# A change to a kernel

A Trainium2 kernel in raw Bass. Each change is traced through the code before it is run; then its result is given, and at the end why.

## The inputs

From the reference program:

~~~python
D_MODEL = 1024
BATCH = 1
SEQ = 512
DEPTH = 1
D_FF = 2816
A_WIDTH = 512
A_GROUPS = 8
A_GROUP_DIM = A_WIDTH // A_GROUPS
CHUNK = 128
B_HEADS = 8
B_QK_DIM = 64
B_V_DIM = 2 * B_QK_DIM
B_WIDTH = B_HEADS * B_V_DIM
ROPE_THETA = 500000.0
ROT_DIM = B_QK_DIM // 4
Q_BLOCK = 128
NORM_EPS = 1e-6
LN_EPS = 1e-5
COL_SIZES = (D_MODEL, D_MODEL, 2 * A_WIDTH,
             B_HEADS * 2 * B_QK_DIM, B_HEADS * 2 * B_QK_DIM, B_WIDTH)
IN_COLS = sum(COL_SIZES)
COL_SPLITS = tuple(int(c) for c in np.cumsum(COL_SIZES)[:-1])
_first_inputs = first_inputs
_narrow_inputs = first_inputs
D_SSM = 512
SSM_GROUP = 16
N_SSM_GROUPS = D_SSM // SSM_GROUP
SSM_STATE = 64
D_ATTN = D_MODEL - D_SSM
HEAD_DIM = 64
N_Q_HEADS = D_ATTN // HEAD_DIM
N_KV_HEADS = 2
Q_PER_KV = N_Q_HEADS // N_KV_HEADS
KV_DIM = N_KV_HEADS * HEAD_DIM
D_IN = D_SSM + D_ATTN + 2 * KV_DIM
WINDOW = 128
BLOCK = 128
N_BUCKETS = 32
MAX_DISTANCE = 128
CONV_WIDTH = 3
N_MOD = 6
EPS = 1e-6
NEG_INF = -1e30
def setup_inputs(seed=0):
    out = dict(first_inputs(seed))
    for name, value in second_inputs(seed + 1).items():
        if name != "x":
            out[name + "_2"] = value
    return out
def setup_inputs(seed=0):
    import zlib
    import numpy as np
    out = dict(_drawn_inputs(seed))
    spreads = {}
    factors = {'a_ln_gain': 4.415,
     'a_ln_bias': 4.485,
     'b_lambda_q1': 53.12,
     'norm1_w_2': 4.799,
     'lam_re_2': 64.0,
     'lam_im_2': 38.496,
     'log_dt_2': 45.56,
     'ssm_b_re_2': 48.976,
     'ssm_b_im_2': 52.64,
     'ssm_c_re_2': 53.52,
     'ssm_c_im_2': 51.296,
     'b_glu_2': 8.0,
     'q_norm_w_2': 8.0,
     'k_norm_w_2': 8.0,
     'sinks_2': 189.535,
     'out_norm_ssm_2': 6.604,
     'out_norm_attn_2': 6.439,
     'norm2_w_2': 4.353,
     'conv_b_2': 8.0}
    for name, (base, spread) in spreads.items():
        noise = np.random.default_rng([zlib.crc32(name.encode()), seed]).standard_normal(out[name].shape)
        drawn = base * np.exp(spread * noise) if base else spread * noise
        out[name] = jnp.asarray(drawn.astype(out[name].dtype))
    for name, factor in factors.items():
        out[name] = (out[name] * factor).astype(out[name].dtype)
    return out
~~~

## The kernel

This version passes the check below. Parts that the changes do not touch are left out, as marked.

~~~python
import itertools
import math
from contextlib import ExitStack
import numpy as np
import concourse.bass as bass
from concourse import mybir
F32 = mybir.dt.float32
F32R = mybir.dt.float32r
BF16 = mybir.dt.bfloat16
I32 = mybir.dt.int32
ALU = mybir.AluOpType
ACT = mybir.ActivationFunctionType
AX = mybir.AxisListType
P = 128
T = 512
TB = T // P
D = 1024
KD = D // P
FF = 2816
KF = FF // P
# ... lines 21 to 23 left out
QK = 64
ROT = 8
LAM_INIT = 0.8 - 0.6 * math.exp(-0.3 * 0)
EPS = 1e-6
# ... lines 28 to 35 left out
PANEL = 2048
PC = 256
DOWN_K = ((0, 6), (6, 6), (12, 5), (17, 5))
GU_STEPS = FF // PC
BESIDE = KF - 6
BESIDE_STEPS = BESIDE // 2
MOD_GROUPS = 6 * D // T
MOD_SLOTS = 4
MOD_STEPS = KD + 2
CHUNK = 8
NC = T // CHUNK
# ... lines 47 to 51 left out
PHASES = {"ffn1": ((0, 1, True, None), (1, BESIDE_STEPS - 1, True, None), (BESIDE_STEPS - 1, BESIDE_STEPS, True, None), (BESIDE_STEPS, GU_STEPS, False, None)),
          "ffn2": (*((i, i + 1, i < MOD_END, i) for i in range(BESIDE_STEPS)), (BESIDE_STEPS, GU_STEPS, False, None))}
MOD_STOP = {"ffn1": BESIDE_STEPS, "ffn2": MOD_END}
MOD_AT = {"ffn1": 0, "ffn2": BESIDE_STEPS}
DOWN_PANELS = 16
# ... lines 57 to 59 left out
BASE = {"ffn1": 0}
# ... lines 61 to 74 left out
ROWS = {}
# ... lines 76 to 89 left out
        self.engine, self.semaphore, self.n = engine, semaphore, 0
# ... lines 91 to 94 left out
def build(nc, inp, rel_onehot, out):
# ... lines 96 to 103 left out
    with ExitStack() as ctx:
# ... lines 105 to 107 left out
        def S(name):
            if name not in sems:
                sems[name] = ctx.enter_context(nc.semaphore(name))
            return sems[name]
        B = [ctx.enter_context(nc.psum_tensor(f"bank{i}", [P, T], F32)) for i in range(8)]
        ident = sb("ident", [P, P])
        ones = sb("ones", [P, P])
# ... lines 115 to 118 left out
        stat = sb("stat", [P, 96])
# ... lines 120 to 124 left out
        mod = sb("mod", [P, 48])
        gain1 = sb("gain1", [P, 2 * KD])
        gain2 = sb("gain2", [P, 2, KD])
# ... lines 128 to 135 left out
        w_raw = [sb(f"w_raw{i}", [P, PANEL]) for i in range(2)]
        w_hi = [sb(f"w_hi{i}", [P, PANEL], F32R) for i in range(2)]
        w_lo = [sb(f"w_lo{i}", [P, PANEL], F32R) for i in range(2)]
        tmp = sb("tmp", [P, 6, T])
        rstd = sb("rstd", [P, T])
# ... lines 141 to 158 left out
        h_hi, h_lo, tz, ca_out = overlay(
            2 * KD,
            (0, "h_hi", [P, KD, T], F32R), (KD, "h_lo", [P, KD, T], F32R),
            (0, "tz", [P, NS, 2, P], F32), (KD, "ca_out", [P, NS, 2, P], F32),
        )
# ... lines 164 to 210 left out
        SW_UNITS = [(b, n) for b in range(TB) for n in range(NKV)]
# ... lines 212 to 225 left out
        def out2_bank(t):
            return B[(0, 1, 2, 3, 4, 6, 5, 0)[t]]
        def sum_bank(name):
            return B[5 if name == "ps" else 7]
        def sw_cols(first, u):
            return stat[:, first + 4 * (u % 2):first + 4 * (u % 2) + 4]
        sb("shared_area", [P, 2 * KF * T])
        def used(n, quarters=4):
            return 4 * n + quarters
        def panel(buf, n, k, c):
# ... lines 236 to 259 stand in the diff
            return extra is not None and extra >= MOD_END
        def down_bank(name, t):
            return B[(4 if name == "ffn3" else 0) + t % 4]
        def bank_of(t):
# ... lines 264 to 270 left out
        PART = {name: (MIX + first, panels, outs) for name, first, panels, outs in MIX_PARTS}
# ... lines 272 to 280 left out
        def beside_done(u):
# ... lines 282 to 284 left out
            at, made = 0, []
# ... lines 286 to 298 left out
        eps_col, half_pi_col, ln_eps_col = (small[:, i:i + 1] for i in (20, 21, 22))
        eps_width_col = {T: EPS * T, D: EPS * D}
# ... lines 301 to 406 left out
        def _(pool):
# ... lines 408 to 451 left out
            def norm(name, before):
                tiles, direct = NORM_PARTS[name]
                for k in range(tiles - direct):
                    wait_x(pool, before, k)
                    done(pool.tensor_tensor(tmp[:, min(k, 1), :], x[:, k, :], x[:, k, :], ALU.mult))
                    if k:
                        ins = pool.tensor_tensor(tmp[:, 0, :], tmp[:, 0, :], tmp[:, 1, :], ALU.add)
                        if k < tiles - direct - 1:
                            done(ins)
                ins.then_inc(S("norm_added"), 1)
# ... lines 462 to 496 left out
                pool.wait_ge(S(f"pair_stored{r}"), 128 * 4)
            for t in range(2):
                for a in range(CHUNK):
# ... lines 500 to 510 stand in the diff
            def split(n, i=None):
                if i is None:
                    if n >= END:
                        return
                    i = n
                    act.wait_ge(S(f"w_landed{i % 2}"), 16 * (n // 2 + 1))
                    if n >= 2:
                        act.wait_ge(S("pe_done"), used(n - 2))
                else:
                    act.wait_ge(S(f"w_landed{i % 2}"), (n - (i % 2)) * 8 + 16)
                    act.wait_ge(S("pe_done"), (n - 2) * 4 + 4)
                act.copy(w_hi[i % 2][:], w_raw[i % 2][:]).then_inc(S("w_hi_done"), 1)
            def norm_squares(name, tiles, ready, between={}):
                count, direct = NORM_PARTS[name]
                for d in range(direct):
                    if d in between:
                        split(between[d])
                    ready(act, count - direct + d)
                    if d >= 2:
                        act.wait_ge(S("norm_summed"), NORM_SUM[name] + d - 1)
                    act.activation(tmp[:, 2 + d % 2, :], tiles[:, count - direct + d, :], ACT.Square).then_inc(S("norm_sq"), 1)
            def norm_root(name, width=D):
                act.wait_ge(S("norm_summed"), sums_of(name))
                act.activation(rstd[:], sum_bank(name)[:], ACT.Abs_reciprocal_sqrt, scale=1.0 / width, bias=eps_col).then_inc(S("norm_root"), 1)
            def norm_cast(name, hi=h_hi, shift=None, ks=None):
                for k in range(NORM_PARTS[name][0]) if ks is None else ks:
                    act.wait_ge(S("norm_h"), NORM_H[name] + k + 1)
                    source = tmp[:, 2 + k % 4, :]
                    if shift is None:
# ... lines 540 to 550 stand in the diff
                    act.activation(h_hi[:, k, :], x[:, k, :], ACT.Identity, scale=gain(k)).then_inc(S("norm_hi"), 1)
            def turned_angles(angles, sines):
                act.activation(sines, angles, ACT.Sin, scale=-TWO_PI).then_inc(S("rot_made"), 1)
                done(act.activation(angles, angles, ACT.Abs))
                act.activation(angles, angles, ACT.Sin, scale=-TWO_PI, bias=half_pi_col).then_inc(S("rot_made"), 1)
# ... lines 556 to 580 left out
            def swiglu(name):
                base = BASE[name]
# ... lines 583 to 640 left out
            def tokens(name, evacuate):
                n = PART[name][0]
                split(n + 2)
                for b in range(TB):
                    if b == TB - 1:
                        split(n + 3)
                    act.wait_ge(S("pe_done"), used(n + 1, b + 1))
                    evacuate(b)
            def features(name, evacuate):
                n, panels, _ = PART[name]
                for i in range(panels):
                    for t in range(2):
                        if t == 1:
                            split(n + i + 2)
                        act.wait_ge(S("pe_done"), used(n + i, 2 * t + 2))
                        evacuate(2 * i + t)
# ... lines 657 to 686 left out
            def values(g):
                def moved(b):
                    act.activation(vtok[:, b, g * T:(g + 1) * T], B[b][:], ACT.Identity, scale=token_roots[:, b:b + 1]).then_inc(S("v_out"), 1)
                    if (g, b) == (1, 1):
                        turned(3)
                tokens(f"v{g}", moved)
# ... lines 693 to 756 left out
            def parts(name, evacuate=None):
                n, panels, outs = PART[name]
# ... lines 759 to 764 left out
            def m_hi_out(t):
                act.wait_ge(S("m_h"), t + 1)
                act.copy(m_hi[:, t, :], tmp[:, t % 4, :]).then_inc(S("m_hi_out"), 1)
            parts("b_proj", m_hi_out)
            parts("w_out", lambda t: scaled_hi("n2", "mixer", lambda k: col("ffn2_norm", k), (t, )))
            norm_squares("n2", x, lambda eng, k: wait_x(eng, "mixer", k))
            split(BASE["ffn2"] + 1)
            norm_root("n2")
# ... lines 773 to 779 stand in the diff
                act.wait_ge(S("pe_done"), used(n + 1, b + 1))
                act.copy(q2_raw[:, b, :], B[b][:]).then_inc(S("q2_out"), 1)
                act.activation(q_sq[:, b, :], B[b][:], ACT.Square).then_inc(S("q2_out"), 1)
            act.wait_ge(S("qk2_ssq"), 1)
            act.activation(stat[:, 0:32], stat[:, 0:32], ACT.Sqrt, scale=1.0 / QK, bias=eps_col).then_inc(S("qk2_root"), 1)
# ... lines 785 to 894 left out
            for k in range(4):
                act.wait_ge(S("glu_out"), k + 1)
                act.activation(ys_sq[:, k, :], ys[:, k, :], ACT.Square).then_inc(S("ys_squared"), 1)
            split(PART["glu"][0] + 2)
            norm_root("ps", T)
            norm_cast("ps", h_hi[:, 0:4])
# ... lines 901 to 907 stand in the diff
                    split(i * 2 + (base + 2 + half), base + half)
                    for t in range(2):
                        act.wait_ge(S("pe_done"), i * 8 + (4 * base + 4 * half + 2 * t + 2))
                        act.wait_ge(S("hid"), i * 2 + (HID["ffn3"] + t + 1))
                        act.activation(tmp[:, 2 * half + t, :], B[2 * half + t][:], ACT.Identity,
                                       scale=col_at("conv_w_2:2", i * 2, KF * half + t),
                                       bias=col_at("conv_b_2", i * 2, KF * half + t)).then_inc(S("ffn3_own"), 1)
# ... lines 915 to 925 left out
        def _(dve):
            done = Steps(dve, S("dve_done"))
            def split(n, i=None):
                if i is None:
                    if n >= END:
                        return
                    i = n
                dve.wait_ge(S("w_hi_done"), n + 1)
                if not isinstance(n, int) or n:
                    dve.wait_ge(S("w_split"), n)
                s = i % 2
                dve.tensor_tensor(w_lo[s][:], w_raw[s][:], w_hi[s][:].bitcast(F32), ALU.subtract).then_inc(S("w_split"), 1)
# ... lines 938 to 944 stand in the diff
                if name == "nm":
                    ins.then_inc(S("rows_made"), 1)
                    dve.wait_ge(S("rows_made"), 3)
                else:
                    done(ins)
# ... lines 950 to 952 left out
                    dve.scalar_tensor_tensor(h_lo[:, k, :], x[:, k, :], gain(k), h_hi[:, k, :].bitcast(F32), ALU.mult, ALU.subtract)                        .then_inc(S("norm_split"), 1)
            def norm(name, tiles, gain, shift=None, hi=None, lo=None, width=D, panel=None, between={}):
                hi, lo = (h_hi, h_lo) if hi is None else (hi, lo)
                count, at = NORM_PARTS[name][0], NORM[name]
                refined_root(name, width)
                for k in range(count + 1):
# ... lines 959 to 967 left out
                    if k:
                        dve.wait_ge(S("norm_hi"), at + k)
                        h, hi_k = tmp[:, 2 + (k - 1) % 4, :], hi[:, k - 1, :].bitcast(F32)
                        if shift is None:
                            ins = dve.tensor_tensor(lo[:, k - 1, :], h, hi_k, ALU.subtract)
# ... lines 973 to 978 stand in the diff
                                  hid_hi[:, bass.ds(i * 2 + t, 1), :].bitcast(F32), ALU.subtract).then_inc(S("hid_split"), 1)
            def turns(angles, n, times, first, count):
                fh_b, fl_b = (s5[:, row, first:first + count].unsqueeze(2).to_broadcast([P, count, times.shape[1]]) for row in (13, 14))
# ... lines 982 to 1088 left out
            def swiglu(name):
                base = BASE[name]
                setup = (s5_matrices, s5_first_angles, s5_second_angles, s5_powers)
                for start, stop, mods, extra in PHASES[name]:
# ... lines 1093 to 1130 left out
                    if extra in range(MOD_END):
                        setup[extra]()
                first = 4 * MOD_AT[name]
                last_col = 4 * groups
                dve.wait_ge(S("rows_t"), 2 * list(PHASES).index(name) + 5)
# ... lines 1136 to 1145 stand in the diff
                            if name != "ffn3":
                                product = tmp[:, 4 + k % 2, :]
                                done(dve.tensor_tensor(product, down_bank(name, k)[:], rstd[:], ALU.mult))
                            dve.scalar_tensor_tensor(x[:, k, :], product, factor(k), x[:, k, :], ALU.mult, ALU.add).then_inc(S(name + "_x"), 1)
                    if c < DOWN_PANELS - 1:
# ... lines 1151 to 1156 left out
            dve.sem_inc(S("hid_split"), 2)
            dve.sem_inc(S("gate_scaled"), 2)
            for name in ("ffn1", "ffn2", "ffn3"):
                dve.sem_inc(S(name + "_x"), 4)
# ... lines 1161 to 1418 left out
            n, panels, _ = PART["b_proj"]
# ... lines 1420 to 1432 left out
            n, panels, _ = PART["w_out"]
# ... lines 1434 to 1440 left out
            split(BASE["ffn2"] + 1)
            swiglu("ffn2")
            down("ffn2", lambda k: 0.5)
            dve.wait_ge(S("mod_made"), 2)
# ... lines 1445 to 1451 stand in the diff
                cosine, sine = rotc[:, 0, own], rotc[:, 1, own]
                t = [scan_t[:, i] for i in range(4)]
                dve.wait_ge(S("bu"), half + 1)
# ... lines 1455 to 1468 left out
                for part, (first, second, op) in enumerate(((cosine, sine, ALU.subtract), (sine, cosine, ALU.add))):
                    done(dve.tensor_tensor(t[0], t[1], first, ALU.mult))
                    done(dve.tensor_tensor(t[2], t[3], second, ALU.mult))
                    ins = dve.tensor_tensor(state[:, part, own, 1:NC], t[0][:, :, 0:NC - 1], t[2][:, :, 0:NC - 1], op)
# ... lines 1473 to 1478 left out
            for b in range(TB):
                dve.wait_ge(S("q2_out"), 2 * b + 2)
                ins = dve.tensor_reduce(stat[:, 8 * b:8 * b + 8], q_sq[:, b, :].rearrange("p (h d) -> p h d", d=QK), AX.X, ALU.add)
# ... lines 1482 to 1515 left out
            def sw_scale(u):
                lo = P if SW_UNITS[u][0] == 0 else 0
# ... lines 1518 to 1544 left out
            def gated(t):
                dve.wait_ge(S("glu_gate"), t + 1)
                dve.tensor_tensor(ys[:, t, :], ys[:, t, :], gate[:, t, :], ALU.mult).then_inc(S("glu_out"), 1)
            gated(0)
            norm("pa", yat, lambda k: col("out_norm_attn_2", k), hi=h_hi[:, 4:8], lo=h_lo[:, 4:8], width=T,
                 between={0: lambda: gated(1), 1: lambda: gated(2), 3: lambda: gated(3)})
            split(PART["glu"][0] + 2)
# ... lines 1552 to 1564 stand in the diff
                    split(i * 2 + (base + 2 + half), base + half)
                    for t in range(2):
                        up, y = B[2 * half + t], tmp[:, 2 * half + t, :]
                        dve.wait_ge(S("ffn3_own"), i * 4 + (2 * half + t + 1))
# ... lines 1569 to 1584 left out
        def _(pe):
# ... lines 1586 to 1589 left out
            def feature_terms(n, k, c, at, hi, lo, wait=None, k0=0):
                wh, wl = panel(w_hi, n, k, c), panel(w_lo, n, k, c)
                for i in range(k):
                    if wait:
                        wait(i)
                    yield wh[:, i, at:at + P], hi[:, k0 + i, :]
                    yield wh[:, i, at:at + P], lo[:, k0 + i, :]
                    yield wl[:, i, at:at + P], hi[:, k0 + i, :]
            def block_of(h, b):
                return h[:, b * P:(b + 1) * P]
            def chunk_steps(h, b):
                return h[:, b::TB]
            def token_terms(n, k, c, b, hi, lo, k0=0, own=block_of):
                wh, wl = panel(w_hi, n, k, c), panel(w_lo, n, k, c)
# ... lines 1604 to 1607 left out
            def stream(out_ap, terms, total, first=True, last=True):
                for i, (stationary, moving) in enumerate(terms):
                    mm = pe.matmul(out_ap, stationary, moving, start=first and i == 0, stop=last and i == total - 1)
                return mm
            def norm(name, only=None):
                tiles, direct = NORM_PARTS[name]
# ... lines 1614 to 1616 left out
                for d in range(direct) if only is None else only:
# ... lines 1618 to 1623 left out
                    elif name == "ps":
                        pe.wait_ge(S("ys_squared"), d + 1)
                        square = ys_sq[:, d, :]
                    else:
                        pe.wait_ge(S("norm_sq"), NORM_SQ[name] + d + 1)
# ... lines 1629 to 1634 stand in the diff
                return lambda k: pe.wait_ge(S("norm_hi"), NORM[name] + k + 1)
            def by_k(n, banks, hi, lo, wait=None, ks=range(KD), first=0, last=KD - 1, wait_hi=None):
                wh, wl = panel(w_hi, n, KD, PC), panel(w_lo, n, KD, PC)
                for k in ks:
                    if wait_hi:
                        wait_hi(k)
                    for part, terms in enumerate((((wh, hi), (wl, hi)), ((wh, lo),))):
                        if wait and part == (1 if wait_hi else 0):
                            wait(k)
                        for t, bank in enumerate(banks):
                            at = slice(t * P, (t + 1) * P)
                            for i, (w, h) in enumerate(terms):
                                mm = pe.matmul(bank[:], w[:, k, at], h[:, k, :], start=k == first and part == 0 and i == 0,
                                               stop=k == last and part == 1)
                            if k == last and part == 1:
                                mm.then_inc(S("pe_done"), 2)
            def first_gate(n, banks, h_name, between):
                wh, wl = panel(w_hi, n, KD, PC), panel(w_lo, n, KD, PC)
# ... lines 1653 to 1659 left out
                pe.wait_ge(S("w_split"), n + 1)
                for k in range(KD):
                    for t, bank in enumerate(banks):
                        mm = pe.matmul(bank[:], wl[:, k, t * P:(t + 1) * P], h_hi[:, k, :], start=False, stop=k == KD - 1)
                        if k == KD - 1:
# ... lines 1665 to 1671 stand in the diff
                                first_gate(base, [B[0], B[1]], h_name, sums)
# ... lines 1673 to 1681 stand in the diff
                                mm = pe.matmul(B[6][0:8, :], row_of[:], part[:],
                                               start=start == 0 and part is mod_hi, stop=stop == MOD_STOP[name] and part is mod_lo)
                            mm.then_inc(S("mod_acc_free"), 1)
                        if paired(extra):
# ... lines 1686 to 1698 left out
            def chunk_pair(i, r):
# ... lines 1700 to 1702 left out
                for s in range(2):
                    for part in range(2):
                        at = (2 * s + part) * P
# ... lines 1706 to 1708 left out
                for s in range(2):
                    st = 2 * pair(i, r) + s
                    at = 2 * P * r + P * s
                    for part in range(2):
                        for half in range(2):
                            own, dst = slice(64 * half, 64 * half + 64), slice(64 * half, 64 * half + SG)
                            mm = pe.matmul(B[5][dst, at:at + P], bb[own, part, st, :], ca[own, r, part, s, 0:P],
                                           start=part == 0, stop=part == 1)
                mm.then_inc(S("pair_pe"), 1)
            def down(name):
# ... lines 1719 to 1738 stand in the diff
            pe.sem_inc(S("mod_acc_free"), 1)
            pe.wait_ge(S("pool_done"), 1)
            idle_products(8, ones[:])
# ... lines 1742 to 1768 left out
            def tokens(name, before, first=None, own=block_of, between=None, inside=None, bank=lambda b: B[b]):
                n = PART[name][0]
                for half in range(2):
                    pe.wait_ge(S("w_split"), n + half + 1)
                    wh, wl = panel(w_hi, n + half, 4, T), panel(w_lo, n + half, 4, T)
# ... lines 1774 to 1785 left out
                    for b in range(TB):
                        if half == 0 and before:
                            pe.wait_ge(S(before[0]), before[1] - 3 + b)
                        if first and b == 0:
                            pe.wait_ge(S("norm_split"), NORM[first] + KD)
                        mm = stream(bank(b)[:], token_terms(n + half, 4, T, b, h_hi, h_lo, 4 * half, own), 12, half == 0, half == 1)
                        if half:
                            mm.then_inc(S("pe_done"), 1)
                            if inside and b == 1:
# ... lines 1795 to 1803 stand in the diff
                    if t >= 4:
                        pe.wait_ge(S(evac), t - 3)
                    elif before:
                        pe.wait_ge(S(before[0]), before[1] - 3 + t)
                    k, c = (4, T) if outs // panels == 4 else (KD, PC)
                    stream(bank(t)[:], feature_terms(n + i, k, c, per * P, hi, lo, wait if t == start else None), 3 * k)\
                        .then_inc(S("pe_done"), 4 // (outs // panels))
# ... lines 1811 to 1907 left out
            def values(u):
                h, i = UNITS[u]
                s = u % 2
                pe.wait_ge(S("at_t_out"), u + 1)
                if u:
                    pe.wait_ge(S("at_o"), u)
                products(B[7][:, 0:P], [(aT[:, s, j * P:(j + 1) * P], vtok[:, j, h * P:(h + 1) * P])
                                            for j in range(i + 1)]).then_inc(S("at_pv"), 1)
# ... lines 1916 to 1936 left out
            for i in range(2):
                pe.wait_ge(S("w_split"), n + i + 1)
                by_k(n + i, [B[2 * i], B[2 * i + 1]], yb_hi, yb_lo, (lambda k: pe.wait_ge(S("yb_split"), k + 1)) if i == 0 else None)
            features("b_proj", "b_proj_out", None, yb_hi, yb_lo, start=4)
            features("w_out", "mixer_x", ("b_proj_out", 8), m_hi, m_lo, lambda k: pe.wait_ge(S("m_split"), k + 1))
            wait_x(pe, "mixer", 5)
# ... lines 1943 to 1951 stand in the diff
                pe.wait_ge(S("q2_out"), 2 * b + 2)
                stream(B[b][:, 0:PC], token_terms(n, KD, PC, b, h_hi, h_lo), 3 * KD).then_inc(S("pe_done"), 1)
            def u2_products():
# ... lines 1955 to 2146 left out
            def out2(i, name, ks):
                pe.wait_ge(S("w_split"), n + i + 1)
                by_k(n + i, [out2_bank(2 * i), out2_bank(2 * i + 1)], h_hi, h_lo,
                     lambda k: pe.wait_ge(S("norm_split"), NORM[name] + k % 4 + 1), ks, first=4, last=3)
            out2(0, "pa", (4, 5, 6, 7))
            norm("ps")
# ... lines 2153 to 2161 stand in the diff
                for half in range(2):
                    wait_x(pe, "ffn3", 4 * half + 3)
                    if b >= 2:
                        pe.wait_ge(S(f"out_turned{half}"), b - 1)
# ... lines 2166 to 2202 left out
~~~

## The check

Each version is built for the chip and then run in the instruction-level simulator with its race detector on. The run must end, and the outputs must be finite and agree with the reference within bounds. A version can fail by a data race, a semaphore race, a deadlock, NaN or inf, wrong values, a read of memory that it has not written, or a refusal by the build. The simulator fills memory that was never written with NaN and refuses most reads of bytes that still belong to an earlier tile.

## Change 1, to the kernel above

~~~diff
--- before.py
+++ after.py
@@ -236,24 +236,37 @@
             return buf[n % 2][:, :k * c].rearrange("p (k c) -> p k c", k=k)
         X_OF = {"start": ("x_turned", 2), "ffn1": ("ffn1_x", 5), "mixer": ("mixer_x", 1), "ffn2": ("ffn2_x", 5),
                 "mix2": ("mix2_x", 1), "ffn3": ("ffn3_x", 5)}
+        HALF = [slice(c * T // 2, (c + 1) * T // 2) for c in range(2)]
+        IN_HALVES = {"ffn2": 2, "mix2": 1}
+        ITEMS = {"p1": [(k, c) for ks in (range(4), range(4, KD)) for c in range(2) for k in ks],
+                 "p2": [(k, c) for c in range(2) for k in range(KD)]}
+        HALF_SUMS = 3
+        HALF_SQ = {"p1": 4, "p2": 3}
         NORM_PARTS = {"n1": (KD, KD), "nm": (KD, 2), "n2": (KD, 2), "p1": (KD, 2), "pa": (4, 4), "ps": (4, 4), "p2": (KD, 2)}
         NORMS = list(NORM_PARTS)
         LATE = ("n1", "nm", "n2")
-        NORM, NORM_SQ, NORM_SUM, NORM_H = {}, {}, {}, {}
+        NORM, NORM_SQ, NORM_SUM, NORM_H, NORM_ROOT = {}, {}, {}, {}, {}
         for name in NORMS:
-            before = [NORM_PARTS[b] for b in NORMS[:len(NORM)]]
-            NORM[name] = sum(tiles for tiles, _ in before)
-            NORM_SQ[name] = sum(NORM_PARTS[b][1] for b in NORMS[:len(NORM) - 1] if b not in ("n1", "pa", "ps"))
-            NORM_H[name] = sum(NORM_PARTS[b][0] for b in NORMS[:len(NORM) - 1] if b not in LATE)
-            NORM_SUM[name] = sum(direct + (direct < tiles) for tiles, direct in before)
+            earlier = NORMS[:len(NORM)]
+            made = {b: len(ITEMS[b]) if b in ITEMS else NORM_PARTS[b][0] for b in earlier}
+            NORM[name] = sum(made.values())
+            NORM_SQ[name] = sum(HALF_SQ.get(b, NORM_PARTS[b][1]) for b in earlier if b not in ("n1", "pa", "ps"))
+            NORM_H[name] = sum(made[b] for b in earlier if b not in LATE)
+            NORM_SUM[name] = sum(2 * HALF_SUMS if b in ITEMS else NORM_PARTS[b][1] + (NORM_PARTS[b][1] < NORM_PARTS[b][0]) for b in earlier)
+            NORM_ROOT[name] = sum(2 if b in ITEMS else 1 for b in earlier)
         ADDED = [name for name in NORMS if NORM_PARTS[name][1] < NORM_PARTS[name][0]]
         def sums_of(name):
             tiles, direct = NORM_PARTS[name]
             return NORM_SUM[name] + direct + (direct < tiles)
         HID = {"ffn1": 0, "ffn2": KF, "ffn3": 2 * KF}
-        def wait_x(eng, stage, k):
+        def wait_x(eng, stage, k, c=1):
             name, first = X_OF[stage]
-            eng.wait_ge(S(name), first + k)
+            tiles = IN_HALVES.get(stage, 0)
+            eng.wait_ge(S(name), first + k + (tiles * c if k >= KD - tiles else 0))
+        def last_bank(k):
+            return B[4 + k % 2]
+        def slot(s):
+            return tmp[:, 2 + (s // 2 + 2) % 4, HALF[s % 2]]
         def pair(i, r):
             return 2 * (i - MOD_END) + r
         def paired(extra):
@@ -500,11 +513,18 @@
                     late, b = divmod(a, TB)
                     at = 64 * t + SG * b
                     pool.dma_start(kernels_dram[at:at + SG, :, late, :], tz_dram[:, :, t, 2 * P * a:2 * P * a + P]).then_inc(S("kernels_stored"), 16)
+            def low_part(n):
+                pool.wait_ge(S("w_hi_done"), n + 1)
+                pool.wait_ge(S("w_split"), n)
+                pool.tensor_tensor(w_lo[n % 2][:], w_raw[n % 2][:], w_hi[n % 2][:].bitcast(F32), ALU.subtract).then_inc(S("w_split"), 1)
             norm("p1", "ffn2")
+            low_part(BASE["mix2"])
+            low_part(BASE["mix2"] + 1)
             wait_x(pool, "ffn2", KD - 1)
             pool.wait_ge(S("band_stored"), 16 * BESIDE_STEPS)
             pool.dma_start(bias[:], bass.AP(band_dram, P - 1, [[BAND - 1, P], [P * BAND, NQ], [1, 2 * P]])).then_inc(S("bias_landed"), 16)
             norm("p2", "mix2")
+            low_part(BASE["ffn3"] + 1)
         @block.scalar
         def _(act):
             done = Steps(act, S("act_done"))
@@ -540,11 +560,18 @@
                         act.copy(hi[:, k, :], source).then_inc(S("norm_hi"), 1)
                     else:
                         act.activation(hi[:, k, :], source, ACT.Identity, bias=shift(k)).then_inc(S("norm_hi"), 1)
-            def norm(name, tiles, ready, shift=None, panel=None, between={}):
-                norm_squares(name, tiles, ready, between)
-                norm_root(name)
-                split(panel)
-                norm_cast(name, shift=shift)
+            def half_square(before, k, halves):
+                wait_x(act, before, k, halves[-1])
+                at = slice(HALF[halves[0]].start, HALF[halves[-1]].stop)
+                act.activation(tmp[:, 2 + k % 2, at], x[:, k, at], ACT.Square).then_inc(S("norm_sq"), 1)
+            def half_root(name, c):
+                act.wait_ge(S("norm_summed"), NORM_SUM[name] + HALF_SUMS * (c + 1))
+                act.activation(rstd[:, HALF[c]], sum_bank(name)[:, HALF[c]], ACT.Abs_reciprocal_sqrt, scale=1.0 / D, bias=eps_col).then_inc(S("norm_root"), 1)
+            def half_cast(name, shift, items):
+                for s in items:
+                    k, c = ITEMS[name][s]
+                    act.wait_ge(S("norm_h"), NORM_H[name] + s + 1)
+                    act.activation(h_hi[:, k, HALF[c]], slot(s), ACT.Identity, bias=shift(k)).then_inc(S("norm_hi"), 1)
             def scaled_hi(name, before, gain, ks):
                 for k in ks:
                     wait_x(act, before, k)
@@ -773,7 +800,18 @@
             swiglu("ffn2")
             down("ffn2")
             act.wait_ge(S("mod_made"), 2)
-            norm("p1", x, lambda eng, k: wait_x(eng, "ffn2", k), panel=BASE["mix2"] + 1, shift=lambda k: mod[:, k:k + 1])
+            done(act.activation(stat[:, 95:96], eps_col, ACT.Abs_reciprocal_sqrt))
+            shift1 = lambda k: mod[:, k:k + 1]
+            half_square("ffn2", 6, (0, ))
+            half_square("ffn2", 7, (0, ))
+            half_root("p1", 0)
+            half_cast("p1", shift1, (0, 1))
+            split(BASE["mix2"] + 1)
+            half_square("ffn2", 6, (1, ))
+            half_square("ffn2", 7, (1, ))
+            half_cast("p1", shift1, (2, 3))
+            half_root("p1", 1)
+            half_cast("p1", shift1, range(4, 2 * KD))
             n = PART["q2"][0]
             split(n + 2)
             for b in range(TB):
@@ -901,7 +939,25 @@
             n = PART["w_out2"][0]
             for i in range(3):
                 split(n + i + 2)
-            norm("p2", x, lambda eng, k: wait_x(eng, "mix2", k), panel=BASE["ffn3"] + 1, shift=lambda k: mod[:, 24 + k:25 + k])
+            shift2 = lambda k: mod[:, 24 + k:25 + k]
+            half_square("mix2", 6, (0, 1))
+            half_square("mix2", 7, (0, ))
+            half_root("p2", 0)
+            half_cast("p2", shift2, (0, 1))
+            half_square("mix2", 7, (1, ))
+            half_cast("p2", shift2, (2, ))
+            half_root("p2", 1)
+            half_cast("p2", shift2, (3, ))
+            n = BASE["ffn3"] + 1
+            act.wait_ge(S(f"w_landed{n % 2}"), 16 * (n // 2 + 1))
+            act.wait_ge(S("pe_done"), used(n - 2))
+            for part in range(2):
+                at = slice(part * PANEL // 2, (part + 1) * PANEL // 2)
+                ins = act.copy(w_hi[n % 2][:, at], w_raw[n % 2][:, at])
+                if part:
+                    ins.then_inc(S("w_hi_done"), 1)
+                half_cast("p2", shift2, (4 + part, ))
+            half_cast("p2", shift2, range(6, 2 * KD))
             base = BASE["ffn3"]
             with act.Fori(0, GU_STEPS) as i:
                 for half in range(2):
@@ -938,7 +994,7 @@
             def refined_root(name, width=D):
                 v, vr = tmp[:, 0, :], tmp[:, 1, :]
                 eps = eps_width_col[width]
-                dve.wait_ge(S("norm_root"), NORMS.index(name) + 1)
+                dve.wait_ge(S("norm_root"), NORM_ROOT[name] + 1)
                 done(dve.scalar_tensor_tensor(v, sum_bank(name)[:], eps, rstd[:], ALU.add, ALU.mult))
                 done(dve.scalar_tensor_tensor(vr, v, -0.5 / width, rstd[:], ALU.mult, ALU.mult))
                 ins = dve.scalar_tensor_tensor(rstd[:], vr, 1.5, rstd[:], ALU.add, ALU.mult)
@@ -973,6 +1029,22 @@
                         else:
                             ins = dve.scalar_tensor_tensor(lo[:, k - 1, :], h, shift(k - 1), hi_k, ALU.add, ALU.subtract)
                         ins.then_inc(S("norm_split"), 1)
+            def half_root(name, c):
+                at = HALF[c]
+                v, vr, r = tmp[:, 0, at], tmp[:, 1, at], rstd[:, at]
+                dve.wait_ge(S("norm_root"), NORM_ROOT[name] + c + 1)
+                done(dve.scalar_tensor_tensor(v, sum_bank(name)[:, at], eps_width_col[D], r, ALU.add, ALU.mult))
+                done(dve.scalar_tensor_tensor(vr, v, -0.5 / D, r, ALU.mult, ALU.mult))
+                done(dve.scalar_tensor_tensor(r, vr, 1.5, r, ALU.add, ALU.mult))
+            def half_h(name, gain, s):
+                k, c = ITEMS[name][s]
+                if s >= 8:
+                    dve.wait_ge(S("norm_split"), NORM[name] + s - 7)
+                dve.scalar_tensor_tensor(slot(s), x[:, k, HALF[c]], gain(k), rstd[:, HALF[c]], ALU.mult, ALU.mult).then_inc(S("norm_h"), 1)
+            def half_lo(name, shift, s):
+                k, c = ITEMS[name][s]
+                dve.wait_ge(S("norm_hi"), NORM[name] + s + 1)
+                dve.scalar_tensor_tensor(h_lo[:, k, HALF[c]], slot(s), shift(k), h_hi[:, k, HALF[c]].bitcast(F32), ALU.add, ALU.subtract).then_inc(S("norm_split"), 1)
             def hid_lo_of(name, i, t, slot):
                 dve.wait_ge(S("hid_hi"), i * 2 + (HID[name] + t + 1))
                 dve.tensor_tensor(hid_lo[:, bass.ds(i * 2 + t, 1), :], tmp[:, slot:slot + 1, :],
@@ -1136,10 +1208,25 @@
                 turned = B[5][:, 0:32].rearrange("p (s g) -> p g s", s=4)[:, 0:groups - MOD_AT[name], :]
                 dve.tensor_tensor(mod[:, first:last_col].rearrange("p (g s) -> p g s", s=4), turned,
                                   cols("b_mod_2")[:, first:last_col].rearrange("p (g s) -> p g s", s=4), ALU.add).then_inc(S("mod_made"), 1)
+            def half_x2(c, ks):
+                for k in ks:
+                    product = tmp[:, 5, HALF[k % 2]] if c else tmp[:, 4 + k % 2, HALF[c]]
+                    dve.wait_ge(S("pe_done"), used(BASE["mix2"] - 1, 2 * c + k % 2 + 1))
+                    done(dve.tensor_tensor(product, last_bank(k)[:, HALF[c]], rstd[:, HALF[c]], ALU.mult))
+                    dve.scalar_tensor_tensor(x[:, k, HALF[c]], product, 0.5, x[:, k, HALF[c]], ALU.mult, ALU.add).then_inc(S("ffn2_x"), 1)
             def down(name, factor, beside=()):
                 base = BASE[name] + 2 * GU_STEPS
                 for c in range(DOWN_PANELS):
-                    if c % 4 == 3:
+                    if name == "ffn2" and c == DOWN_PANELS - 2:
+                        for k in (6, 7):
+                            product = tmp[:, 4 + k % 2, :]
+                            dve.wait_ge(S("pe_done"), used(base + c))
+                            done(dve.tensor_tensor(product, down_bank(name, k)[:], rstd[:], ALU.mult))
+                            done(dve.scalar_tensor_tensor(x[:, k, :], product, factor(k), x[:, k, :], ALU.mult, ALU.add))
+                        continue
+                    if name == "ffn2" and c == DOWN_PANELS - 1:
+                        half_x2(0, (6, 7))
+                    elif c % 4 == 3:
                         for k in (c // 4 * 2, c // 4 * 2 + 1):
                             dve.wait_ge(S("pe_done"), used(base + c, 2 * (k % 2) + 2))
                             product = down_bank(name, k)[:]
@@ -1445,7 +1532,26 @@
             for i, name in enumerate(("norm1_w_2", "norm2_w_2")):
                 at = 8 + 24 * i
                 done(dve.scalar_tensor_tensor(gain2[:, i, :], mod[:, at:at + 8], 1.0, cols(name), ALU.add, ALU.mult))
-            norm("p1", x, lambda k: gain2[:, 0, k:k + 1], lambda k: mod[:, k:k + 1], panel=BASE["mix2"] + 1)
+            p1 = lambda s: half_h("p1", lambda k: gain2[:, 0, k:k + 1], s)
+            p1_lo = lambda s: half_lo("p1", lambda k: mod[:, k:k + 1], s)
+            half_root("p1", 0)
+            p1(0)
+            p1(1)
+            p1_lo(0)
+            half_x2(1, (6, ))
+            p1_lo(1)
+            half_x2(1, (7, ))
+            wait_x(dve, "ffn2", KD - 1)
+            p1(2)
+            p1(3)
+            p1_lo(2)
+            p1_lo(3)
+            half_root("p1", 1)
+            for s in range(4, 2 * KD + 1):
+                if s < 2 * KD:
+                    p1(s)
+                if s > 4:
+                    p1_lo(s - 1)
             def chunks(half):
                 re, im = (input_bank(half, part)[:].rearrange("p (s c) -> p s c", c=NC) for part in range(2))
                 own = slice(NS // 2 * half, NS // 2 * half + NS // 2)
@@ -1552,13 +1658,33 @@
             norm("ps", ys, lambda k: col("out_norm_ssm_2", k), hi=h_hi[:, 0:4], lo=h_lo[:, 0:4], width=T)
             n, panels, _ = PART["w_out2"]
             for i in range(panels):
-                for t in range(2 * i, 2 * i + 2):
+                for t in range(2 * i, min(2 * i + 2, KD - 1)):
                     dve.wait_ge(S("pe_done"), used(n + i, 2 * (t % 2) + 2))
                     dve.scalar_tensor_tensor(x[:, t, :], out2_bank(t)[:], mod[:, 16 + t:17 + t], x[:, t, :],
                                              ALU.mult, ALU.add).then_inc(S("mix2_x"), 1)
                 if i < panels - 1:
                     split(n + i + 2)
-            norm("p2", x, lambda k: gain2[:, 1, k:k + 1], lambda k: mod[:, 24 + k:25 + k], panel=BASE["ffn3"] + 1)
+            def half_x7(c):
+                dve.wait_ge(S("pe_done"), used(n + 3, 3 + c))
+                dve.scalar_tensor_tensor(x[:, 7, HALF[c]], out2_bank(7)[:, HALF[c]], mod[:, 23:24], x[:, 7, HALF[c]],
+                                         ALU.mult, ALU.add).then_inc(S("mix2_x"), 1)
+            p2 = lambda s: half_h("p2", lambda k: gain2[:, 1, k:k + 1], s)
+            p2_lo = lambda s: half_lo("p2", lambda k: mod[:, 24 + k:25 + k], s)
+            half_x7(0)
+            half_root("p2", 0)
+            p2(0)
+            p2(1)
+            p2_lo(0)
+            half_x7(1)
+            p2_lo(1)
+            p2(2)
+            p2(3)
+            p2_lo(2)
+            half_root("p2", 1)
+            for s in range(4, 2 * KD + 1):
+                if s < 2 * KD:
+                    p2(s)
+                p2_lo(s - 1)
             base = BASE["ffn3"]
             with dve.Fori(0, GU_STEPS) as i:
                 for half in range(2):
@@ -1629,6 +1755,21 @@
                         square = tmp[:, 2 + d % 2, :]
                     pe.matmul(sum_bank(name)[:], ones[:], square, start=direct == tiles and d == 0,
                               stop=d == direct - 1).then_inc(S("norm_summed"), 1)
+            def half_sums(name, c, squares):
+                bank = sum_bank(name)[:, HALF[c]]
+                pe.wait_ge(S("norm_added"), ADDED.index(name) + 1)
+                pe.matmul(bank, ones[:], tmp[:, 0, HALF[c]], start=True, stop=False).then_inc(S("norm_summed"), 1)
+                for k, n in zip((6, 7), squares):
+                    pe.wait_ge(S("norm_sq"), NORM_SQ[name] + n)
+                    pe.matmul(bank, ones[:], tmp[:, 2 + k % 2, HALF[c]], start=False, stop=k == 7).then_inc(S("norm_summed"), 1)
+            def ready_item(name, k, c, low):
+                pe.wait_ge(S("norm_split" if low else "norm_hi"), NORM[name] + ITEMS[name].index((k, c)) + 1)
+            def half_terms(n, k, c, at, half, hi, lo, k0=0):
+                wh, wl = panel(w_hi, n, k, c), panel(w_lo, n, k, c)
+                for i in range(k):
+                    yield wh[:, i, at:at + P], hi[:, k0 + i, HALF[half]]
+                    yield wh[:, i, at:at + P], lo[:, k0 + i, HALF[half]]
+                    yield wl[:, i, at:at + P], hi[:, k0 + i, HALF[half]]
             def ready(name):
                 return lambda k: pe.wait_ge(S("norm_split"), NORM[name] + k + 1)
             def ready_hi(name):
@@ -1665,7 +1806,7 @@
                             mm.then_inc(S("pe_done"), 2)
             def gate_up(name, h_name, free, sums=None):
                 base = BASE[name]
-                for start, stop, mods, extra in PHASES.get(name, ((0, GU_STEPS, False, None),)):
+                for start, stop, mods, extra in PHASES.get(name, ((1, GU_STEPS, False, None),)):
                     with pe.Fori(start, stop) as i:
                         for half in range(2):
                             if sums and start == 0 and half == 0:
@@ -1673,9 +1814,7 @@
                                 continue
                             pe.wait_ge(S("w_split"), i * 2 + (base + half + 1))
                             free(i, half)
-                            wait = not sums and half == 0
-                            by_k(base + half, [B[2 * half], B[2 * half + 1]], h_hi, h_lo, ready(h_name) if wait else None,
-                                 wait_hi=ready_hi(h_name) if wait else None)
+                            by_k(base + half, [B[2 * half], B[2 * half + 1]], h_hi, h_lo)
                         if mods:
                             pe.wait_ge(S("mod_step"), i * MOD_STEPS + ((MOD_AT[name] + 1) * MOD_STEPS + MOD_SLOTS))
                             for part in (mod_hi, mod_lo):
@@ -1719,20 +1858,29 @@
                 base = BASE[name] + 2 * GU_STEPS
                 if name != "ffn3":
                     pe.wait_ge(S("gate_scaled"), HID[name] + KF + 2)
-                with pe.Fori(0, 2) as j:
-                    for c in range(8):
-                        k0, kn = DOWN_K[c % 4]
-                        pe.wait_ge(S("w_split"), j * 8 + (base + c + 1))
-                        pe.wait_ge(S("hid_split"), HID[name] + k0 + kn + 2)
-                        if c % 4 == 0:
-                            pe.wait_ge(S(name + "_x"), j * 4 + (c // 4 * 2 + 2))
-                        for t in range(2):
-                            terms = feature_terms(base + c, kn, PC, t * P, hid_hi, hid_lo, None, k0)
-                            mm = stream(down_bank(name, c // 4 * 2 + t)[:], terms, 3 * kn, c % 4 == 0, c % 4 == 3)
-                            if c % 4 == 3:
-                                mm.then_inc(S("pe_done"), 2)
-                        if c % 4 < 3:
-                            mm.then_inc(S("pe_done"), 4)
+                for first, end in ((0, 1), (1, 2)) if name == "ffn2" else ((0, 2), ):
+                    with pe.Fori(first, end) as j:
+                        for c in range(8):
+                            k0, kn = DOWN_K[c % 4]
+                            pe.wait_ge(S("w_split"), j * 8 + (base + c + 1))
+                            pe.wait_ge(S("hid_split"), HID[name] + k0 + kn + 2)
+                            if c % 4 == 0:
+                                pe.wait_ge(S(name + "_x"), j * 4 + (c // 4 * 2 + 2))
+                            if first and c == 7:
+                                for half in range(2):
+                                    for t in range(2):
+                                        terms = half_terms(base + c, kn, PC, t * P, half, hid_hi, hid_lo, k0)
+                                        stream(last_bank(6 + t)[:, HALF[half]], terms, 3 * kn).then_inc(S("pe_done"), 1)
+                                    if half == 0:
+                                        half_sums("p1", 0, (1, 2))
+                                continue
+                            for t in range(2):
+                                terms = feature_terms(base + c, kn, PC, t * P, hid_hi, hid_lo, None, k0)
+                                mm = stream(down_bank(name, c // 4 * 2 + t)[:], terms, 3 * kn, c % 4 == 0, c % 4 == 3 or (first == 1 and c == 6))
+                                if c % 4 == 3:
+                                    mm.then_inc(S("pe_done"), 2)
+                            if c % 4 < 3:
+                                mm.then_inc(S("pe_done"), 4)
             def idle_products(count, moving):
                 for _ in range(count):
                     pe.matmul(B[4][:, 0:moving.shape[1]], ones[:], moving, start=True, stop=True)
@@ -1795,9 +1943,9 @@
                                 inside()
                     if half == 0:
                         mm.then_inc(S("pe_done"), 4)
-            def features(name, evac, before, hi, lo, wait=None, start=0, bank=bank_of):
+            def features(name, evac, before, hi, lo, wait=None, start=0, bank=bank_of, end=None):
                 n, panels, outs = PART[name]
-                for t in range(start, outs):
+                for t in range(start, end or outs):
                     i, per = divmod(t, outs // panels)
                     if per == 0:
                         pe.wait_ge(S("w_split"), n + i + 1)
@@ -1943,9 +2091,25 @@
             gate_up("ffn2", "n2", swiglu_free("ffn2"), lambda: norm("n2"))
             down("ffn2")
             pe.wait_ge(S("mod_made"), 2)
-            norm("p1")
-            idle_products(9, x[:, 0, 0:2 * P])
-            tokens("q2", None, "p1")
+            n = PART["q2"][0]
+            for half in range(2):
+                pe.wait_ge(S("w_split"), n + half + 1)
+                wh, wl = panel(w_hi, n + half, 4, T), panel(w_lo, n + half, 4, T)
+                for c in range(2):
+                    for i in range(4):
+                        k = 4 * half + i
+                        for low, terms in ((False, ((h_hi, wh), (h_hi, wl))), (True, ((h_lo, wh), ))):
+                            ready_item("p1", k, c, low)
+                            for b in (2 * c, 2 * c + 1):
+                                for j, (h, w) in enumerate(terms):
+                                    mm = pe.matmul(B[b][:], block_of(h[:, k], b), w[:, i, :], start=k == 0 and not low and j == 0,
+                                                   stop=k == KD - 1 and low)
+                                if k == KD - 1 and low:
+                                    mm.then_inc(S("pe_done"), 1)
+                        if (half, c, i) == (0, 0, 1):
+                            half_sums("p1", 1, (3, 4))
+                if half == 0:
+                    mm.then_inc(S("pe_done"), 4)
             n = PART["kv2"][0]
             pe.wait_ge(S("w_split"), n + 1)
             for b in range(TB):
@@ -2153,9 +2317,53 @@
             out2(1, "pa", (4, 5, 6, 7))
             out2(0, "ps", (0, 1, 2, 3))
             out2(1, "ps", (0, 1, 2, 3))
-            features("w_out2", "mix2_x", None, h_hi, h_lo, start=4, bank=out2_bank)
-            norm("p2")
-            idle_products(9, x[:, 0, 0:2 * P])
+            features("w_out2", "mix2_x", None, h_hi, h_lo, start=4, bank=out2_bank, end=KD - 1)
+            pe.wait_ge(S("mix2_x"), KD - 4)
+            for c in range(2):
+                stream(out2_bank(7)[:, HALF[c]], half_terms(n + 3, KD, PC, P, c, h_hi, h_lo), 3 * KD).then_inc(S("pe_done"), 1)
+                if c == 0:
+                    half_sums("p2", 0, (1, 2))
+            def first_step():
+                n = BASE["ffn3"]
+                def gate(k, c):
+                    wh, wl = panel(w_hi, n, KD, PC), panel(w_lo, n, KD, PC)
+                    for low, terms in ((False, ((wh, h_hi), (wl, h_hi))), (True, ((wh, h_lo), ))):
+                        ready_item("p2", k, c, low)
+                        for t in range(2):
+                            for j, (w, h) in enumerate(terms):
+                                mm = pe.matmul(B[t][:, HALF[c]], w[:, k, t * P:(t + 1) * P], h[:, k, HALF[c]],
+                                               start=k == 0 and not low and j == 0, stop=k == KD - 1 and low)
+                            if (k, c, low) == (KD - 1, 1, True):
+                                mm.then_inc(S("pe_done"), 2)
+                def up(k, c):
+                    wh = panel(w_hi, n + 1, KD, PC)
+                    if (k, c) == (0, 0):
+                        pe.wait_ge(S("w_hi_done"), n + 2)
+                    for t in range(2):
+                        for h in (h_hi, h_lo):
+                            pe.matmul(B[2 + t][:, HALF[c]], wh[:, k, t * P:(t + 1) * P], h[:, k, HALF[c]], start=k == 0 and h is h_hi, stop=False)
+                def up_low(c):
+                    wl = panel(w_lo, n + 1, KD, PC)
+                    for t in range(2):
+                        for k in range(KD):
+                            mm = pe.matmul(B[2 + t][:, HALF[c]], wl[:, k, t * P:(t + 1) * P], h_hi[:, k, HALF[c]], start=False, stop=k == KD - 1)
+                        if c:
+                            mm.then_inc(S("pe_done"), 2)
+                pe.wait_ge(S("w_split"), n + 1)
+                for k in range(KD):
+                    gate(k, 0)
+                    if k == 1:
+                        half_sums("p2", 1, (1, 3))
+                    for u in {4: (0, 1, 2), 5: (3, ), 6: (4, ), 7: (5, 6, 7)}.get(k, ()):
+                        up(u, 0)
+                for k in range(KD):
+                    gate(k, 1)
+                pe.wait_ge(S("w_split"), n + 2)
+                up_low(0)
+                for k in range(KD):
+                    up(k, 1)
+                up_low(1)
+            first_step()
             gate_up("ffn3", "p2", lambda i, half: pe.wait_ge(S("ffn3_conv"), i * 8 + (4 * half + 4)))
             down("ffn3")
             for b in range(TB):
~~~

### Trace

1. Hunks in order.
- Constants: `HALF`, `ITEMS` (16 items per p-norm), new `NORM*` tables, `wait_x` with half `c`, `last_bank` (B4, B5), `slot` (tmp rows 2–5 by halves).
- Pool: `low_part` writes `w_lo` for three panels, increments `w_split`.
- Act: `half_square`, `half_root` (reads B7 halves), `half_cast`; p1 and p2 sequences.
- Dve: `NORM_ROOT`, `half_root` (reads B7 halves), `half_h`, `half_lo`, `half_x2`, changed `down`, p1 and p2 sequences, `half_x7` (B0 halves).
- Pe: `half_sums` (writes B7 halves), `gate_up` from step 1, `down` split, q2 products by item, `first_step`.

2. Counters. `NORM`: p1 24, pa 40, ps 44, p2 48. `NORM_SQ`: p1 4, p2 8. `NORM_H`: p1 0, pa 16, ps 20, p2 24. `NORM_SUM`: n1 0, nm 8, n2 11, p1 14, pa 20, ps 24, p2 28. `NORM_ROOT`: p1 3, pa 5, ps 6, p2 7. Increments issued agree: p1 has 4 squares, 6 sums, 2 roots, 16 items; p2 has 3 squares.

3. `ffn2_x`. It starts at 4; k=0..5 bring 5..10; panel c=14 uses `done` only; `half_x2(0,(6,7))` gives 11, 12; `half_x2(1,…)` gives 13, 14. `wait_x("ffn2",6,0)`=11, (7,0)=12, (6,1)=13, (7,1)=14. These match. `mix2_x`: t=0..6 give 1..7, `half_x7` 8 and 9; `wait_x("mix2",6,1)`=7, (7,0)=8, (7,1)=9. Matching too.

4. `pe_done` in down ffn2, j=1. At c=6 banks B2, B3 stop and +4 follows; dve waits `used(base+14)`. At c=7 four streams add 1 each: B4 half 0, B5 half 0, B4 half 1, B5 half 1. `half_x2` waits quarter `2c + k%2 + 1` = 1, 2, 3, 4, provided `BASE["mix2"]-1` is panel base+15; `BASE` is left out. The sum x + 0.5·rstd·(partial c4..6) + 0.5·rstd·(partial c7) is the same linear update.

5. Does dve read B4 while pe writes B4? Pe order at c=7: stream B4[:, 0:256] (+1), stream B5[:, 0:256] (+1), `half_sums("p1",0,(1,2))`, then stream B4[:, 256:512]. Inside `half_sums` pe waits `norm_sq` ≥ 5 and ≥ 6. Square 5 follows `ffn2_x` ≥ 11, which follows `done(dve.tensor_tensor(product, last_bank(6)[:, HALF[0]]…))`; square 6 follows 12, after the B5 read. So half-0 reads finish before half-1 writes. Half-1 reads wait quarters 3 and 4; at quarter 3 pe writes B5 while dve reads B4, different banks. Closed by the `norm_sq` waits.

6. B7 in p1, half 0 against half 1. Act `half_root("p1",0)` waits `norm_summed` ≥ 17, reads B7[:, 0:256], `norm_root` 4; dve reads the same after 4. Pe `half_sums("p1",1)` comes after `ready_item` for item 1 low, `norm_split` ≥ 26, which dve issues after its `half_root` reads completed through `done`. Its `start=True` clears bits of the bank, but half 0 is finished. Act root of half 1 waits 20, dve waits 5. Ordered.

7. tmp in p1. Pool sums into tmp[:,0] for k=0..5; dve `half_root(0)` overwrites tmp[:,0/1, half 0] after `norm_root` 4, after the matmul reading it. Half 1 of tmp[:,0] is read by `half_sums(1)` before root 5. Slots: s=0,1 row 4; s=2,3 row 5; s=4,5 row 2; s=6,7 row 3. `p1(0)` writes tmp[4, half 0], last read by the `ffn2_x` 11 instruction; the chain square, sum, root orders it. `p1(1)` writes tmp[4, half 1], read at c=14 under `done`. `half_x2(1,6)` writes tmp[5, half 0], read by the 12 instruction, again ordered through root 4. `wait_x(dve,"ffn2",7)`=14 stands before `p1(2)`, `p1(3)` overwrite row 5. Rows 2, 3: act squares half 1 there; `p1(4)` follows root 5, after sum 20. For s≥8 `norm_split` ≥ NORM+s−7 frees the slot.

8. `rstd` in p1. Half 0 is rewritten by act after sum 17, after dve's half-0 reads. Half 1 still holds the n2 value for `half_x2(1,…)`; act root 1 follows sum 20, squares 7, 8, `ffn2_x` 14. Closed.

9. Deadlock test p1. Act: cast 0,1; `split(mix2+1)` waits `pe_done` of panel base+15, which pe completes before q2; squares need 13, 14, which dve gives after `p1_lo(0)`, `p1_lo(1)`; casts 2,3 need `norm_h` 3,4, issued without waiting on pe; root 1 needs sum 20, pe having items 0,1. Pe first needs `w_split` ≥ mix2+1 from pool `low_part(mix2)`. No cycle is seen.

10. Who increments `w_split` for panel mix2? Dve `down` ends each trip with `if c < DOWN_PANELS - 1:` and a left-out body, at c=14 the split of base+16 = mix2 if it follows the n+2 pattern; the new `continue` at c=14 skips it and pool takes it. Pool waits `w_hi_done` ≥ n+1 and `w_split` ≥ n, so increments remain serial. The order on pool is `norm("p1")` first; that norm needs only x 0..5 (≤10), available by c=11. `low_part(mix2)` overwrites `w_lo` of panel base+14; act's split of mix2 waited `used(n-2)`, which orders it. The body is not printed, so the count is not confirmed there.

11. q2 accumulation. Each B[b] holds one group; start at k=0 first term, stop at k=7 low. B0..B3 were read by dve down (B2, B3 at c=14 under `done`), before any `norm_h`. `pe_done`: +4 at half 0, then b=0,1,2,3 +1 each in order. At half 0 the last `mm` gets only the +4. `h_hi` overwrite follows pe's sums, later than the ffn2 gate matmuls.

12. p2, B0. Pe streams B0 half 0 (quarter 3; t=6 gave 2), `half_sums("p2",0,(1,2))` waits square 10, after `mix2_x` 8, after the read; then half 1 is written (quarter 4). But act casts items 0,1 write `h_hi[:, 0/1, half 0]` while pe streams `h[:, k, half 1]`: disjoint bytes; half 0 reads precede sum 31, matmuls completing in order. Half-1 items start at s=8, after root 9. Does `gate(0,0)` write B0[:, 0:256] while dve `half_x7(1)` reads B0[:, 256:512]? Pe: after the half-1 stream it waits `w_split` ≥ n+1 and `ready_item("p2",0,0,False)`, `norm_hi` ≥ 49, then `pe.matmul(B[0][:, HALF[0]]…)`. Dve order: `p2(0)`, `p2(1)`, `p2_lo(0)` (waits `norm_hi` 49), `half_x7(1)` reading `out2_bank(7)` = B[0]. Pe's later waits, `norm_split` 49 and `norm_hi` 50, precede `half_x7(1)` in meaning; only `norm_split` 50 follows it in queue order. So the gate(0,0) matmuls, including the low term released by `p2_lo(0)` itself, and the gate(1,0) high terms are unordered against the B0 read. The Trainium skill, "PSUM — Partial Sum Buffer", states that two engines on one bank × quadrant collide even at disjoint columns. All 128 partitions are used by both.

13. Remaining in `first_step`. B0/B1: half 0 group ends before `gate(0,1)` starts. B2: `up(0,0)` starts half 0; `up_low(0)` completes it before `up(0,1)` clears the bank. Act reads tmp[2] squares before `p2(4)`, via root 9. `free(1,0)` waits `ffn3_conv` 12, as before. Pool reads only SBUF; `w_lo` is float32r written from pool, on which the Trainium skill does not say.

14. Weighing. Counts and values trace through. The one open fault is step 12: pe writes to B0 half 0 and dve reads B0 half 1 with no ordering wait, both released at nearly the same moment. It escapes only if the detector goes by bytes rather than banks. Forecast: a PSUM bank conflict reported as a data race, with a pass as second outcome.

Verdict before the run: it fails with a data race (chance of passing: 35 in 100).

### Result

The version failed with a data race.

~~~text
PsumBankConflict: PSUM bank conflict (core 0): PE WRITE(bank0) and the earlier DVE READ(bank0) both use PSUM bank 0, partitions 0-31, and nothing orders them: the earlier instruction is DVE instruction #1339 and engine PE is only synchronized with DVE instructions through #1336.
Prior Instruction I-5741 : DVE TensorScalarPtr wait:S[pe_done]>=480 out=[dt.float32@x_set+3840:[[4096, 128], [1, 256]]] in=[dt.float32@bank0_set+256:[[512, 128], [1, 256]], dt.float32@mod_set+23:[[48, 128], [1, 1]], dt.float32@x_set+3840:[[4096, 128], [1, 256]]] op0=AluOpType.mult reverse0=False op1=AluOpType.add reverse1=False apply_transpose=False is_tensor_scalar_addr=False is_scalar_tensor_tensor=True is_tensor_tensor_scan=False negate_second_output=False  update:S[mix2_x]++1
Current Instruction I-12245 :  PE Matmult wait:S[norm_hi]>=49 out=[dt.float32@bank0_set:[[512, 128], [1, 256]]] in=[dt.float32r@h_hi_set:[[4096, 128], [1, 256]], dt.float32r@w_hi0_set:[[2048, 128], [1, 128]]] start_tensor_calc=True stop_tensor_calc=False tile_size=(128, 128) tile_position=(0, 0) 
~~~

## Trying a fix

Step 12 found it: the message's DVE #1339 is `half_x7(1)` reading bank0 columns 256 on, and the PE matmul waiting `norm_hi` >= 49 is `gate(0, 0)`. PE's waits reach only DVE #1336. `first_step` needs a wait for `mix2_x` 9, that read's own increment.

~~~diff
--- before.py
+++ after.py
@@ -2364,4 +2364,5 @@
                     up(k, 1)
                 up_low(1)
+            wait_x(pe, "mix2", KD - 1)
             first_step()
             gate_up("ffn3", "p2", lambda i, half: pe.wait_ge(S("ffn3_conv"), i * 8 + (4 * half + 4)))
~~~

`wait_x(pe, "mix2", KD - 1)` gives 1 + 7 + 1 = 9, the last `mix2_x` increment, so every matmul of `first_step` follows the B0 read. No cycle appears: `half_x7(1)` needs only the already issued half-1 stream and act's first cast, which rests on `half_sums("p2", 0, (1, 2))`. No count changes. The remaining risk is a later fault in `first_step` or the ffn3 loop that this stop hid; its banks and slots trace through as ordered. Chance of passing: 84 in 100.

The patched version passed the check.

The pass confirms that the wait for `mix2_x` 9 cures the fault: no `first_step` matmul precedes the last read of B0. It gives up the overlap of `gate(0, 0)` with `half_x7(1)`; the rest of the change stays. Putting half 1 of tile 7 in B4, read for tile 4 by `mix2_x` 5, could keep that overlap. Where lines of the ffn3 loop are left out, the try's remark on banks and slots rests on the pass alone. The patched version was not run on a chip.

## Why change 1 failed

The rule comes from the Trainium skill, "PSUM — Partial Sum Buffer": two engines on one bank × quadrant collide even at disjoint columns. Where the accesses overlap on a chip, the run ends with status 1004 and the read mostly returns wrong data.

In the passing kernel the read of `out2_bank(7)` was whole. The gate matmuls came after `norm("p2")`, whose squares waited `wait_x(eng, "mix2", k)` up to k = 7.

The trace in hindsight. Step 12 decided it, and the message names the pair that it gave. One sentence of step 13 is false: act does not read the squares in `tmp[2]`. `half_square` on act writes them and pe reads them in `half_sums`. The order through root 9 before `p2(4)` still holds, so the verdict does not change. In step 9 it is false that `norm_h` 3 and 4 are issued without waiting on pe: on dve `p1(2)` and `p1(3)` stand behind `half_x2(1, …)`, which waits for `pe_done`. Pe issues those half-1 streams before q2, so still no cycle follows.

The result settles the doubt of step 14: for accesses of two engines to one PSUM bank the detector does not go by bytes, since the two accesses share none. The build also accepted the pool write to `w_lo` doubted in step 13, and p1 did not deadlock (step 9).

Steps 4 and 10 rested on left-out lines (`BASE`, the split in `down`) and said so. Step 9 took the same `BASE` value without marking it. The patched version ran to the end within the bounds, which fits those counts. No second fault showed.

To carry over. When a PSUM tile is split into column halves so that work overlaps, check every access to that bank by another engine, reads included, against the accesses to the other half. Disjoint columns of one bank and quadrant still need a wait that orders the two accesses; separate banks or separate quadrants do not.
